# A change to a kernel

A Trainium2 kernel in Tile. Each change is traced through the code before it is run; then its result is given, and at the end why.

## The inputs

From the reference program:

~~~python
D_MODEL = 1024
BATCH = 1
SEQ = 512
DEPTH = 2
N_A_LAYERS = DEPTH // 2
N_B_LAYERS = DEPTH - N_A_LAYERS
SSM_EXPAND = 2
SSM_D_INNER = SSM_EXPAND * D_MODEL
SSM_HEAD_DIM = 64
SSM_HEADS = SSM_D_INNER // SSM_HEAD_DIM
SSM_GROUPS = 4
SSM_HEADS_PER_GROUP = SSM_HEADS // SSM_GROUPS
SSM_STATE = 128
SSM_CONV = 4
SSM_CHUNK = 128
SSM_CONV_DIM = SSM_D_INNER + 2 * SSM_GROUPS * SSM_STATE
SSM_IN_DIM = 2 * SSM_D_INNER + 2 * SSM_GROUPS * SSM_STATE + SSM_HEADS
SB_HEADS = 16
SB_HEAD_DIM = 64
SB_WIDTH = SB_HEADS * SB_HEAD_DIM
SB_BLOCK = 128
D_FF = 2816
FFN_CONV = 3
PLE_DIM = 256
NORM_EPS = 1e-6
SSM_NORM_EPS = 1e-5
kernel_name = "yoco_mamba2_stickbreak_hybrid"
~~~

The reference program's inputs, by name, type and shape:

~~~text
x: float32 [1, 512, 1024]
p: float32 [2, 1, 512, 256]
attn_norm: float32 [2, 1024]
ffn_norm: float32 [2, 1024]
ple_norm: float32 [2, 1024]
ssm_in_proj: float32 [1, 1024, 5152]
ssm_conv_w: float32 [1, 4, 3072]
ssm_conv_b: float32 [1, 3072]
ssm_dt_bias: float32 [1, 32]
ssm_a_log: float32 [1, 32]
ssm_d: float32 [1, 32]
ssm_norm: float32 [1, 2048]
ssm_out_proj: float32 [1, 2048, 1024]
kv_norm: float32 [1024]
w_kv: float32 [1024, 2048]
w_q: float32 [1, 1024, 1024]
w_o: float32 [1, 1024, 1024]
ffn_up: float32 [2, 1024, 5632]
ffn_conv_w: float32 [2, 3, 5632]
ffn_conv_b: float32 [2, 5632]
ffn_down: float32 [2, 2816, 1024]
ple_gate: float32 [2, 1024, 1024]
ple_proj: float32 [2, 256, 1024]
final_norm: float32 [1024]
~~~

## The kernel

This version passes the check below.

~~~python
from contextlib import ExitStack, nullcontext
from functools import partial
import numpy as np
import concourse.bass as bass
import concourse.tile as tile
from concourse import mybir
from concourse._compat import with_exitstack
F32 = mybir.dt.float32
F32R = mybir.dt.float32r
AF = mybir.ActivationFunctionType
ALU = mybir.AluOpType
P = 128
T = 512
NCH = 4
KD = 8
NG = 4
NHEAD = 32
PRI = 60
MASKED = -(2.0 ** 100)
def _plan():
    def full(name, kt, ms):
        return [(name, k, m) for m in ms for k in range(kt)]
    o = full("in", 8, list(range(32, 40)) + [16, 17, 18, 19, 20])
    for q in range(11):
        o += full("in", 8, [q, 21 + q])
    o += full("in", 8, range(11, 16))
    o += [("out", k, m) for m in range(3) for k in range(8)]
    o += [("out", k, m) for m in range(3) for k in range(8, 12)] + full("out", 12, [3])
    o += [("out", k, m) for m in range(4) for k in range(12, 16)]
    o += full("out", 16, range(4, 8))
    for i in "01":
        o += full("up" + i, 8, [f for j in range(22) for f in (j, 22 + j)])
        o += full("dn" + i, 22, range(8))
        o += full("pp" + i, 2, range(8))
        o += full("pg" + i, 8, range(8))
        if i == "0":
            o += full("q", 8, [0]) + full("k", 8, [0]) + full("v", 8, [0])
            o += full("q", 8, [1])
            for p in range(8):
                if p < 7:
                    o += full("k", 8, [p + 1]) + full("v", 8, [p + 1])
                if p < 6:
                    o += full("q", 8, [p + 2])
            o += full("o", 6, range(3)) + [("o", 6, m) for m in range(3)] + full("o", 7, [3, 4, 5])
            o += [("o", 7, m) for m in range(6)] + full("o", 8, [6, 7])
    assert len(o) % 8 == 0
    return o
PLAN = _plan()
NUNIT = len(PLAN) // 8
PRM = {}
_o = 0
for _n, _w in (
    ("fn0", 8), ("pn0", 8), ("an1", 8), ("fn1", 8), ("pn1", 8), ("kvn", 8), ("fin", 8),
    ("scw", 96), ("scb", 24), ("fcw0", 132), ("fcb0", 44), ("fcw1", 132), ("fcb1", 44),
    ("snw", 16), ("dsk", 16), ("dtb", 32), ("alog", 32),
):
    PRM[_n] = (_o, _o + _w)
    _o += _w
NPRM = _o
class Weights:
    def __init__(self, nc, pool, src, ahead=2):
        self.nc, self.pool, self.src, self.ahead = nc, pool, src, ahead
        self.units, self.made, self.pos, self.gains = {}, 0, 0, {}
    def make(self, u, between=None):
        nc = self.nc
        raw = self.pool.tile([P, 8, P], F32, tag="raw", name="raw", bufs=3)
        cuts = 2 if u < 1 else 1
        parts = [slice(c * 8 // cuts, (c + 1) * 8 // cuts) for c in range(cuts)]
        for c, part in enumerate(parts):
            nc.sync.dma_start(
                out=raw[:, part].rearrange("p k m -> p (k m)"),
                in_=self.src[u][:, c * KD * P // cuts:(c + 1) * KD * P // cuts],
            )
            if between:
                between()
        name = PLAN[8 * u][0]
        if name in self.gains:
            nc.gpsimd.tensor_tensor(
                out=raw, in0=raw, in1=self.gains[name].unsqueeze(2).to_broadcast([P, 8, P]), op=ALU.mult
            )
        hi = self.pool.tile([P, 8, P], F32R, tag="whi", name="whi", bufs=3)
        lo = self.pool.tile([P, 8, P], F32R, tag="wlo", name="wlo", bufs=3)
        for c, part in enumerate(parts):
            e = nc.gpsimd if u == 0 and c else nc.vector
            nc.scalar.copy(out=hi[:, part], in_=raw[:, part])
            e.tensor_tensor(out=lo[:, part], in0=raw[:, part], in1=hi[:, part].bitcast(F32), op=ALU.subtract)
        self.units[u] = (hi, lo)
    def next(self, what):
        assert PLAN[self.pos] == what, (PLAN[self.pos], what)
        u, i = divmod(self.pos, 8)
        while self.made < min(NUNIT, u + 1 + self.ahead):
            self.make(self.made)
            self.made += 1
        self.pos += 1
        hi, lo = self.units[u]
        return hi[:, i], lo[:, i]
@with_exitstack
def tile_yoco(ctx: ExitStack, tc: tile.TileContext, xT, pT, prm, cst, csb, wdt, wts, out, dbg=None):
    nc = tc.nc
    V, G, A, PE = nc.vector, nc.gpsimd, nc.scalar, nc.tensor
    const = ctx.enter_context(tc.tile_pool(name="const", bufs=1))
    wp = ctx.enter_context(tc.tile_pool(name="wp", bufs=3))
    sb = ctx.enter_context(tc.tile_pool(name="sb", bufs=1))
    dram = ctx.enter_context(tc.tile_pool(name="dram", bufs=1, space=bass.MemoryType.DRAM))
    ps = ctx.enter_context(tc.tile_pool(name="ps", bufs=1, space=bass.MemoryType.PSUM))
    ctx.enter_context(tc.manual_schedule(engines={mybir.EngineType.PE}))
    def H(dt=F32, shape=(P, T), name="h"):
        return sb.tile(list(shape), dt, tag="H", name=name, bufs=44)
    def S(tag, bufs, dt=F32, name=None):
        return sb.tile([P, T], dt, tag=tag, name=name or tag, bufs=bufs)
    def acc_bank(name="acc"):
        return ps.tile([P, T], F32, tag="acc", name=name, bufs=3)
    def aux_bank(name="aux"):
        return ps.tile([P, T], F32, tag="aux", name=name, bufs=5)
    wg = const.tile([P, KD + KD * NHEAD], F32, name="wg")
    nc.sync.dma_start(out=wg, in_=wdt)
    ga, wd = wg[:, 0:KD], wg[:, KD:].rearrange("p (k m) -> p k m", k=KD)
    wdr = const.tile([P, KD, 2 * NHEAD], F32R, name="wdr")
    A.copy(out=wdr[:, :, 0:NHEAD], in_=wd)
    V.tensor_tensor(
        out=wdr[:, :, NHEAD:], in0=wd, in1=wdr[:, :, 0:NHEAD].bitcast(F32), op=ALU.subtract
    )
    xt, xl = [], iter(range(KD))
    def load_x():
        for _ in range(KD // 2):
            x_k = sb.tile([P, T], F32, tag="X", name="x_k", bufs=8)
            nc.sync.dma_start(out=x_k, in_=xT[:, next(xl)])
            xt.append(x_k)
    wt = Weights(nc, wp, wts)
    wt.make(0, load_x)
    wt.made = 1
    pm = const.tile([P, NPRM], F32, name="pm")
    ct = const.tile([P, 288], F32, name="ct")
    ident, tri, id2 = ct[:, 0:128], ct[:, 128:256], ct[:, 256:288]
    onesr = const.tile([P, P], F32R, name="onesr")
    ones = onesr.bitcast(F32)
    mhalf = const.tile([P, 4], F32, name="mhalf")
    G.memset(mhalf, -0.5)
    def par(n):
        return pm[:, PRM[n][0]:PRM[n][1]]
    hi_act = [None]
    def split(src, gain=None, hi_eng="a", lo_eng="v", hi=None, lo=None):
        hi = hi or H(F32R, name="hi")
        lo = lo or H(F32R, name="lo")
        if gain is None:
            (A.copy if hi_eng == "a" else V.tensor_copy)(out=hi, in_=src)
            (V if lo_eng == "v" else G).tensor_tensor(out=lo, in0=src, in1=hi.bitcast(F32), op=ALU.subtract)
        else:
            if hi_eng == "a":
                hi_act[0] = A.activation(out=hi, in_=src, func=AF.Identity, scale=gain)
            else:
                V.tensor_scalar(out=hi, in0=src, scalar1=gain, scalar2=None, op0=ALU.mult)
            V.scalar_tensor_tensor(
                out=lo, in0=src, scalar=gain, in1=hi.bitcast(F32), op0=ALU.mult, op1=ALU.subtract
            )
        return hi, lo
    def product(acc, name, m, ks, rhs, start=True, stop=True, hooks=None):
        ks = list(ks)
        for n, k in enumerate(ks):
            if hooks and n in hooks:
                hooks[n]()
            wh, wl = wt.next((name, k, m))
            xh, xl = rhs[k]
            PE.matmul(acc, lhsT=wl, rhs=xh, start=start and n == 0, stop=False)
            PE.matmul(acc, lhsT=wh, rhs=xl, start=False, stop=False)
            PE.matmul(acc, lhsT=wh, rhs=xh, start=False, stop=stop and n == len(ks) - 1)
    class Norm:
        def __init__(self, n, eps, kt, late=False):
            self.n, self.eps, self.kt, self.k, self.r = n, eps, kt, 0, None
            self.late, self.acc = late, S("acc_sq", 1)
        def add(self, src, cuts=1):
            last = self.k == self.kt - 1
            t = self.acc if self.k == 0 else S("sq", 2)
            for c in range(cuts):
                cs = slice(c * T // cuts, (c + 1) * T // cuts)
                A.activation(out=t[:, cs], in_=src[:, cs], func=AF.Square)
            self.sq = t
            if self.k and not (last and self.late):
                G.tensor_tensor(out=self.acc, in0=self.acc, in1=t, op=ALU.add)
            self.k += 1
        def sums(self):
            pt = aux_bank("nsum")
            for n, a in enumerate([self.acc, self.sq] if self.late else [self.acc]):
                for c in range(NCH):
                    PE.matmul(
                        pt[:, c:c + 1], lhsT=a[:, c * P:(c + 1) * P], rhs=ones[:, 0:1],
                        start=n == 0 and c == 0, stop=n == int(self.late) and c == NCH - 1, skip_group_check=True,
                    )
            with tc.high_priority(offset=100):
                self.scales(pt)
        def scales(self, pt):
            ms = const.tile([P, NCH], F32, tag="ms", name="ms", bufs=2)
            V.tensor_scalar(
                out=ms, in0=pt[:, 0:NCH], scalar1=1.0 / self.n, scalar2=self.eps, op0=ALU.mult, op1=ALU.add
            )
            G.tensor_tensor(out=ms, in0=ms, in1=mhalf, op=ALU.pow)
            cut = [slice(c * P, (c + 1) * P) for c in range(NCH)]
            if self.late:
                self.dg = [S("dg", 2)]
                for c, cs in enumerate(cut):
                    if c % 2:
                        A.activation(out=self.dg[0][:, cs], in_=ident, func=AF.Identity, scale=ms[:, c:c + 1])
                    else:
                        V.tensor_scalar(
                            out=self.dg[0][:, cs], in0=ident, scalar1=ms[:, c:c + 1], scalar2=None, op0=ALU.mult
                        )
                return
            hi, lo = self.dg = S("dg", 2, F32R), S("dg", 2, F32R)
            for c, cs in enumerate(cut):
                V.tensor_scalar(out=hi[:, cs], in0=ident, scalar1=ms[:, c:c + 1], scalar2=None, op0=ALU.mult)
                V.scalar_tensor_tensor(
                    out=lo[:, cs], in0=ident, scalar=ms[:, c:c + 1], in1=hi[:, cs].bitcast(F32),
                    op0=ALU.mult, op1=ALU.subtract,
                )
        def spread(self):
            self.pr = aux_bank("nspr")
            for n, a in enumerate(self.dg):
                PE.matmul(
                    self.pr, lhsT=ones if self.late else onesr, rhs=a, start=n == 0, stop=n == len(self.dg) - 1
                )
            self.r = S("r", 2)
            A.copy(out=self.r, in_=self.pr)
    def residual(k, acc, norm, gain):
        V.tensor_tensor(out=xt[k], in0=acc, in1=xt[k], op=ALU.add)
        r = split(xt[k], gain)
        norm.add(xt[k])
        return r
    LO = [slice(0, 64), slice(64, 128)]
    n0 = Norm(1024, 1e-6, KD)
    xg = []
    for k in range(KD):
        xg.append(split(xt[k], ga[:, k:k + 1], hi_eng="va"[k % 2]))
    last_hi = hi_act[0]
    dt_ps = aux_bank()
    b0 = acc_bank()
    for k in range(KD):
        for i in range(2):
            PE.matmul(
                dt_ps[0:64], lhsT=wdr[:, k], rhs=xg[k][i], start=k == 0 and i == 0, stop=k == KD - 1 and i == 1,
            )
        product(b0, "in", 32, [k], xg, start=k == 0, stop=k == KD - 1)
    for k in range(KD):
        with tc.issue_after(last_hi.ins) if k > 2 else nullcontext():
            n0.add(xt[k])
    nc.sync.dma_start(out=ct, in_=cst)
    nc.sync.dma_start(out=pm, in_=prm)
    V.tensor_scalar(out=onesr, in0=ident, scalar1=0.0, scalar2=1.0, op0=ALU.mult, op1=ALU.add)
    for a in (par("scw"), par("scb")):
        V.tensor_scalar(out=a, in0=a, scalar1=0.5, scalar2=None, op0=ALU.mult)
    for i in "01":
        cw = par("fcw" + i).rearrange("p (j two k) -> p j two k", two=2, k=3)[:, :, 0]
        cb = par("fcb" + i).rearrange("p (j two) -> p j two", two=2)[:, :, 0]
        V.tensor_scalar(out=cw, in0=cw, scalar1=0.5, scalar2=None, op0=ALU.mult)
        V.tensor_scalar(out=cb, in0=cb, scalar1=0.5, scalar2=None, op0=ALU.mult)
    def conv(acc, r, w, b, taps, f):
        t = S("t", 2)
        V.tensor_tensor(out=t, in0=acc, in1=r, op=ALU.mult)
        c = S("c", 3)
        A.activation(
            out=c, in_=t, func=AF.Identity, scale=w[:, f * taps + taps - 1:f * taps + taps], bias=b[:, f:f + 1]
        )
        for s in range(1, taps):
            i = f * taps + taps - 1 - s
            V.scalar_tensor_tensor(
                out=c[:, s:], in0=t[:, :T - s], scalar=w[:, i:i + 1], in1=c[:, s:], op0=ALU.mult, op1=ALU.add
            )
        return c
    def xbc_ps(f, hooks=None):
        acc = acc_bank()
        product(acc, "in", 16 + f, range(KD), xg, hooks=hooks)
        return acc
    def xbc(f, acc=None):
        acc = acc or xbc_ps(f)
        with tc.high_priority(offset=PRI):
            return silu_conv(f, acc)
    def silu_conv(f, acc):
        c = conv(acc, n0.r, par("scw"), par("scb"), 4, f)
        th = S("th", 1)
        A.activation(out=th, in_=c, func=AF.Tanh)
        o = H(name="xbc") if f < 16 else sb.tile([P, T], F32, tag="X", name="bc", bufs=8)
        V.scalar_tensor_tensor(out=o, in0=th, scalar=1.0, in1=c, op0=ALU.add, op1=ALU.mult)
        return o
    b1 = xbc_ps(17)
    b2 = xbc_ps(18, hooks={0: n0.sums, 6: n0.spread})
    dtr = S("e", 3, name="dtr")
    with tc.high_priority(offset=200):
        V.tensor_tensor(out=dtr[0:64], in0=dt_ps[0:64], in1=n0.r[0:64], op=ALU.mult)
    bT = [xbc(16, b0), xbc(17, b1), xbc(18, b2)]
    tok = H(shape=(P, 4, P), name="tok")
    dt, acs, dst, esum = (tok[:, i] for i in range(4))
    tmp = S("d", 6, name="tmp").rearrange("p (i m) -> p i m", m=P)
    xd, u, sx, q_ = (tmp[:, i] for i in range(4))
    tm2 = S("d", 6, name="tm2").rearrange("p (i m) -> p i m", m=P)
    s2, mx, ea, adt = (tm2[:, i] for i in range(4))
    def dt_part1():
        pt = aux_bank()
        for c in range(NCH):
            PE.matmul(
                pt[:, c * 32:(c + 1) * 32], lhsT=dtr[0:64, c * P:(c + 1) * P], rhs=id2[0:64], start=True, stop=True
            )
        with tc.high_priority(offset=400):
            dt_chain(pt)
    def dt_chain(pt):
        V.tensor_tensor(
            out=xd.rearrange("p (c h) -> p c h", c=NCH), in0=pt[:, 0:P].rearrange("p (c h) -> p c h", c=NCH),
            in1=par("dtb").unsqueeze(1).to_broadcast([P, NCH, NHEAD]), op=ALU.add,
        )
        V.tensor_scalar(out=mx, in0=xd, scalar1=0.0, scalar2=None, op0=ALU.max)
        V.scalar_tensor_tensor(out=u, in0=mx, scalar=-2.0, in1=xd, op0=ALU.mult, op1=ALU.add)
        A.activation(out=u, in_=u, func=AF.Exp)
        V.tensor_scalar(out=sx, in0=u, scalar1=2.0, scalar2=None, op0=ALU.add)
        V.reciprocal(out=sx, in_=sx)
        V.tensor_tensor(out=sx, in0=sx, in1=u, op=ALU.mult)
        V.tensor_tensor(out=s2, in0=sx, in1=sx, op=ALU.mult)
        V.tensor_scalar(out=q_, in0=s2, scalar1=1.0 / 15, scalar2=None, op0=ALU.mult)
        for k in (13, 11, 9, 7, 5, 3):
            V.scalar_tensor_tensor(out=q_, in0=q_, scalar=1.0 / k, in1=s2, op0=ALU.add, op1=ALU.mult)
        V.scalar_tensor_tensor(out=q_, in0=q_, scalar=1.0, in1=sx, op0=ALU.add, op1=ALU.mult)
        V.scalar_tensor_tensor(out=dt, in0=q_, scalar=2.0, in1=mx, op0=ALU.mult, op1=ALU.add)
        A.activation(out=ea[:, 0:NHEAD], in_=par("alog"), func=AF.Exp)
        V.scalar_tensor_tensor(
            out=adt.rearrange("p (c h) -> p c h", c=NCH), in0=dt.rearrange("p (c h) -> p c h", c=NCH), scalar=-1.0,
            in1=ea[:, 0:NHEAD].unsqueeze(1).to_broadcast([P, NCH, NHEAD]), op0=ALU.mult, op1=ALU.mult,
        )
    def dt_part2():
        pa = aux_bank()
        PE.matmul(pa[:, 0:P], lhsT=tri, rhs=adt, start=True, stop=True)
        PE.matmul(pa[:, P:2 * P], lhsT=ones, rhs=adt, start=True, stop=True)
        V.tensor_copy(out=acs, in_=pa[:, 0:P])
        V.tensor_tensor(out=dst, in0=pa[:, P:2 * P], in1=acs, op=ALU.subtract)
        A.activation(out=dst, in_=dst, func=AF.Exp)
        A.activation(out=esum, in_=pa[:, P:2 * P], func=AF.Exp)
    rows = dram.tile([NHEAD, T], F32, name="rows")
    def dt_part3():
        pr = aux_bank()
        for c in range(NCH):
            PE.transpose(out=pr[0:NHEAD, c * P:(c + 1) * P], in_=acs[:, c * 32:(c + 1) * 32], identity=ident)
        rs = S("t", 2, name="rs")
        V.tensor_copy(out=rs[0:NHEAD], in_=pr[0:NHEAD])
        nc.sync.dma_start(out=rows, in_=rs[0:NHEAD])
    bT.append(xbc(19, xbc_ps(19, hooks={3: dt_part1})))
    cT = [xbc(20), xbc(21), xbc(22, xbc_ps(22, hooks={6: dt_part2})), xbc(23)]
    def heads(a, g):
        return lambda c: a[:, c * 32 + g * 8:c * 32 + g * 8 + 8].unsqueeze(2).to_broadcast([P, 8, 64])
    def v8(a):
        return a.rearrange("p (h d) -> p h d", h=8)
    xs = {}
    GRP, ROWS, PAIR = {}, {}, {}
    def grp_a(g):
        pcb = aux_bank("pcb")
        for c in range(NCH):
            cs = slice(c * P, (c + 1) * P)
            PE.matmul(pcb[:, cs], lhsT=bT[g][:, cs], rhs=cT[g][:, cs], start=True, stop=True)
        cb = H(name="cb")
        V.tensor_tensor(
            out=cb.rearrange("p (c l) -> p c l", c=NCH), in0=pcb.rearrange("p (c l) -> p c l", c=NCH),
            in1=tri.unsqueeze(1).to_broadcast([P, NCH, P]), op=ALU.mult,
        )
        pb = aux_bank("pb")
        for c in range(NCH - 1):
            PE.transpose(out=pb[:, c * P:(c + 1) * P], in_=bT[g][:, c * P:(c + 1) * P], identity=ident)
        btok = H(name="btok")
        A.copy(out=btok[:, 0:3 * P], in_=pb[:, 0:3 * P])
        GRP[g] = dict(cb=cb, btok=btok, xr=[], xrd=[], prev=[None])
    def grp_x(g, c):
        px = aux_bank("px")
        for j in range(4):
            PE.transpose(out=px[:, j * P:(j + 1) * P], in_=xs[4 * g + j][:, c * P:(c + 1) * P], identity=ident)
        x_c = H(name="xr")
        with tc.high_priority(offset=150):
            V.tensor_tensor(out=v8(x_c), in0=v8(px), in1=heads(dt, g)(c), op=ALU.mult)
            GRP[g]["xr"].append(x_c)
            if c < NCH - 1:
                xd_c = H(name="xrd")
                G.tensor_tensor(out=v8(xd_c), in0=v8(x_c), in1=heads(dst, g)(c), op=ALU.mult)
                GRP[g]["xrd"].append(xd_c)
    def grp_s(g, c):
        G_ = GRP[g]
        pst = aux_bank("pst")
        PE.matmul(pst, lhsT=G_["btok"][:, c * P:(c + 1) * P], rhs=G_["xrd"][c], start=True, stop=True)
        st = H(name="st")
        if c == 0:
            A.copy(out=st, in_=pst)
        else:
            G.tensor_tensor(out=v8(st), in0=v8(G_["prev"][c]), in1=heads(esum, g)(c), op=ALU.mult)
            V.tensor_tensor(out=st, in0=pst, in1=st, op=ALU.add)
        G_["prev"].append(st)
    def load_rows(q):
        ROWS[q] = []
        for h in (2 * q, 2 * q + 1):
            d = S("d", 6)
            nc.sync.dma_start(out=d, in_=rows[h:h + 1].to_broadcast([P, T]))
            ROWS[q].append(d)
    def pair_a(q):
        g, j = divmod(q, 4)
        cb = GRP[g]["cb"]
        mts = []
        e = S("e", 3)
        for i in range(2):
            h = 2 * q + i
            d = ROWS[q][i]
            A.activation(out=e[LO[i], P:], in_=d[LO[i], P:], func=AF.Exp)
            for c in range(NCH):
                cs = slice(c * P, (c + 1) * P)
                A.activation(
                    out=d[:, cs], in_=d[:, cs], func=AF.Relu, scale=-1.0, bias=acs[:, c * 32 + h:c * 32 + h + 1]
                )
            A.activation(out=d, in_=d, func=AF.Exp, scale=-1.0)
            (G if i else V).tensor_tensor(out=d, in0=d, in1=cb, op=ALU.mult)
            mts.append(d)
        PAIR[q] = (mts, e)
    def pair_b(q, sz):
        g, j = divmod(q, 4)
        mts, e = PAIR.pop(q)
        xr, prev = GRP[g]["xr"], GRP[g]["prev"]
        py = aux_bank("py")
        for c in range(NCH):
            for i in range(2):
                PE.matmul(
                    py[i * 64:(i + 1) * 64, c * P:(c + 1) * P], lhsT=xr[c][:, (2 * j + i) * 64:(2 * j + i + 1) * 64],
                    rhs=mts[i][:, c * P:(c + 1) * P], start=True, stop=True,
                )
        po = aux_bank("po")
        for c in range(1, NCH):
            cs = slice(c * P, (c + 1) * P)
            PE.matmul(po[:, cs], lhsT=prev[c][:, j * P:(j + 1) * P], rhs=cT[g][:, cs], start=True, stop=True)
        V.tensor_tensor(out=e[:, P:], in0=po[:, P:], in1=e[:, P:], op=ALU.mult)
        y = H(name="y")
        V.scalar_tensor_tensor(
            out=y, in0=xs[q], scalar=par("dsk")[:, q:q + 1], in1=py, op0=ALU.mult, op1=ALU.add
        )
        G.tensor_tensor(out=y[:, P:], in0=y[:, P:], in1=e[:, P:], op=ALU.add)
        V.scalar_tensor_tensor(out=y, in0=sz, scalar=0.5, in1=y, op0=ALU.mult, op1=ALU.mult)
        return y
    def z_tile(q, hooks=None):
        acc = acc_bank()
        product(acc, "in", q, range(KD), xg, hooks=hooks)
        t = S("t", 2)
        V.tensor_tensor(out=t, in0=acc, in1=n0.r, op=ALU.mult)
        th = S("th", 1)
        A.activation(out=th, in_=t, func=AF.Tanh, scale=0.5)
        o = H(name="sz")
        V.scalar_tensor_tensor(out=o, in0=th, scalar=1.0, in1=t, op0=ALU.add, op1=ALU.mult)
        return o
    gn = [None] * 16
    gts, gnorm = {}, {}
    def grp_norm(g):
        for j in range(4):
            f = 4 * g + j
            V.scalar_tensor_tensor(
                out=gts[f], in0=gts[f], scalar=par("snw")[:, f:f + 1], in1=gnorm[g].r, op0=ALU.mult, op1=ALU.mult
            )
            if dbg:
                dbg("g", f, gts[f])
            gn[f] = split(gts[f], hi=S("ot", 8, F32R) if f < 8 else None)
    for j in range(4):
        xs[j] = xbc(j, xbc_ps(j, hooks={0: dt_part3}) if j == 0 else None)
        if j == 1:
            load_rows(0)
            load_rows(1)
        if j == 2:
            grp_a(0)
    xs[4] = xbc(4)
    pair_a(0)
    szs = {}
    accs = []
    nrm = Norm(1024, 1e-6, KD)
    for q in range(16):
        g, j = divmod(q, 4)
        if j == 0:
            gnorm[g] = Norm(512, 1e-5, 4)
        if 0 < q < 15:
            load_rows(q + 1)
        hk = {1: gnorm[g - 1].sums, 7: gnorm[g - 1].spread} if j == 1 and g else None
        if j == 0:
            hk = {n: partial(grp_x, g, c) for c, n in enumerate((3, 4, 5, 6) if g else (4, 5, 6, 7))}
        if q < 11:
            szs[q] = z_tile(q, hooks=hk)
        elif q < 13:
            szs[2 * q - 11] = z_tile(2 * q - 11, hooks=hk)
        elif q == 13:
            szs[15] = z_tile(15, hooks=hk)
        else:
            accs.append(acc_bank())
            product(accs[-1], "out", q - 13, range(8), gn, stop=False)
        if j == 1 and g:
            grp_norm(g - 1)
        if q < 15:
            pair_a(q + 1)
        if j == 1 and g < 3:
            grp_a(g + 1)
        hx = {n: partial(grp_s, g, c) for c, n in enumerate((1, 3, 5) if g else (3, 5, 7))} if j == 0 else None
        if q < 11:
            xs[q + 5] = xbc(q + 5, xbc_ps(q + 5, hooks=hx))
        elif q < 13:
            szs[2 * q - 10] = z_tile(2 * q - 10, hooks=hx)
        gts[q] = pair_b(q, szs.pop(q))
        gnorm[g].add(gts[q])
        if q == 13:
            accs.append(acc_bank())
            product(accs[-1], "out", 0, range(8), gn, stop=False)
    for k in range(KD):
        xt[k] = sb.tile([P, T], F32, tag="X", name="x_k", bufs=8)
        nc.sync.dma_start(out=xt[k], in_=xT[:, k])
    product(accs[0], "out", 0, range(8, 12), gn, start=False, stop=False)
    product(accs[1], "out", 1, range(8, 12), gn, start=False, stop=False)
    product(accs[2], "out", 2, range(8, 12), gn, start=False, stop=False, hooks={0: gnorm[3].sums})
    accs.append(aux_bank("acc3"))
    product(accs[3], "out", 3, range(12), gn, stop=False, hooks={2: gnorm[3].spread})
    grp_norm(3)
    xg = []
    def res_out(m, acc):
        xg.append(residual(m, acc, nrm, par("fn0")[:, m:m + 1]))
        if dbg:
            dbg("x1", m, xt[m])
    for m in range(4):
        product(accs[m], "out", m, range(12, 16), gn, start=False)
        res_out(m, accs[m])
    for m in range(4, KD):
        acc = acc_bank()
        product(acc, "out", m, range(16), gn)
        res_out(m, acc)
    def layer_tail(i, xg, nrm, nrm_next, next_split):
        h, cs, wait = [], [], []
        def glu(acc, f):
            cs.append(conv(acc, nrm.r, par(f"fcw{i}"), par(f"fcb{i}"), 3, f))
            if f % 2:
                c0, c1 = cs[-2:]
                th = S("th", 1)
                A.activation(out=th, in_=c0, func=AF.Tanh)
                V.scalar_tensor_tensor(out=th, in0=th, scalar=1.0, in1=c0, op0=ALU.add, op1=ALU.mult)
                hf = S("d", 6, name="hf")
                G.tensor_tensor(out=hf, in0=th, in1=c1, op=ALU.mult)
                h.append(split(hf))
        for f in range(44):
            acc = acc_bank()
            m = f // 2 + 22 * (f % 2)
            product(acc, f"up{i}", m, range(KD), xg, hooks={0: {7: nrm.sums}, 1: {6: nrm.spread}}.get(f))
            wait.append((acc, f))
            if f >= 1:
                for a_ in wait:
                    glu(*a_)
                wait = []
        nrm = Norm(1024, 1e-6, KD)
        pk = []
        for k in range(2):
            p_k = S("e", 3, name="p_k") if k else S("t", 2, name="p_k")
            nc.sync.dma_start(out=p_k, in_=pT[i][:, k])
            hi, lo = S("d", 6, F32R, name="ph"), S("d", 6, F32R, name="pl")
            A.copy(out=hi, in_=p_k)
            V.tensor_tensor(out=lo, in0=p_k, in1=hi.bitcast(F32), op=ALU.subtract)
            pk.append((hi, lo))
        xg = []
        for m in range(KD):
            acc = acc_bank()
            product(acc, f"dn{i}", m, range(22), h)
            xg.append(residual(m, acc, nrm, par(f"pn{i}")[:, m:m + 1]))
            if dbg:
                dbg(f"xf{i}", m, xt[m])
        pp = []
        for m in range(KD):
            acc = acc_bank()
            product(acc, f"pp{i}", m, range(2), pk)
            pp_m = H(name="pp")
            A.copy(out=pp_m, in_=acc)
            pp.append(pp_m)
        nrm.sums()
        res = []
        for m in range(KD):
            acc = acc_bank()
            product(acc, f"pg{i}", m, range(KD), xg, hooks={6: nrm.spread} if m == 0 else None)
            t = S("t", 2)
            cuts = 1 if next_split or m < KD - 1 else 2
            for c in range(cuts):
                cs = slice(c * T // cuts, (c + 1) * T // cuts)
                V.tensor_tensor(out=t[:, cs], in0=acc[:, cs], in1=nrm.r[:, cs], op=ALU.mult)
                A.activation(out=t[:, cs], in_=t[:, cs], func=AF.Tanh, scale=0.5)
            for c in range(cuts):
                cs = slice(c * T // cuts, (c + 1) * T // cuts)
                V.scalar_tensor_tensor(
                    out=t[:, cs], in0=t[:, cs], scalar=1.0, in1=pp[m][:, cs], op0=ALU.add, op1=ALU.mult
                )
                V.scalar_tensor_tensor(
                    out=xt[m][:, cs], in0=t[:, cs], scalar=0.5, in1=xt[m][:, cs], op0=ALU.mult, op1=ALU.add
                )
            if next_split:
                res.append(split(xt[m]))
            nrm_next.add(xt[m], cuts)
            if not next_split:
                res.append(H(name="xo"))
                A.activation(out=res[m], in_=xt[m], func=AF.Identity, scale=par("fin")[:, m:m + 1])
            if dbg:
                dbg(f"xp{i}", m, xt[m])
        return res
    n_kv = Norm(1024, 1e-6, KD)
    wt.gains = {"q": par("an1"), "k": par("kvn"), "v": par("kvn")}
    xg = layer_tail(0, xg, nrm, n_kv, True)
    cbt = S("d", 6, name="cbt")
    nc.sync.dma_start(out=cbt, in_=csb)
    cr = H(F32R, name="cr")
    A.copy(out=cr, in_=cbt)
    ntri, nones, mask = cr[:, 0:128], cr[:, 128:256], cr[:, 256:512]
    identr = const.tile([P, P], F32R, name="identr")
    A.copy(out=identr, in_=ident)
    qs, ks, vs = {}, {}, {}
    def proj(name, m, hooks=None):
        acc = acc_bank()
        product(acc, name, m, range(KD), xg, hooks=hooks)
        return acc
    def q_split(p, acc):
        t = S("t", 2)
        V.scalar_tensor_tensor(out=t, in0=acc, scalar=0.125, in1=n_kv.r, op0=ALU.mult, op1=ALU.mult)
        qs[p] = []
        for i in range(2):
            me, ot = LO[i], LO[1 - i]
            qh, ql = H(F32R, name="qh"), H(F32R, name="ql")
            V.tensor_copy(out=qh[me], in_=t[me])
            V.tensor_copy(out=qh[ot], in_=t[me])
            V.tensor_tensor(out=ql[me], in0=t[me], in1=qh[me].bitcast(F32), op=ALU.subtract)
            V.tensor_copy(out=ql[ot], in_=ql[me].bitcast(F32))
            qs[p].append((qh, ql))
    def k_split(p, acc):
        t = S("t", 2)
        V.tensor_tensor(out=t, in0=acc, in1=n_kv.r, op=ALU.mult)
        ks[p] = []
        for i in range(2):
            me, ot = LO[i], LO[1 - i]
            kk = H(F32R, name="kk")
            V.tensor_copy(out=kk[me], in_=t[me])
            V.tensor_tensor(out=kk[ot], in0=t[me], in1=kk[me].bitcast(F32), op=ALU.subtract)
            ks[p].append(kk)
    def v_evac(p, acc):
        t = S("t", 2, name="v")
        V.tensor_tensor(out=t, in0=acc, in1=n_kv.r, op=ALU.mult)
        vs[p] = t
    def v_split(p):
        t = vs[p]
        pv = acc_bank("pv")
        for c in range(NCH):
            PE.transpose(out=pv[:, c * P:(c + 1) * P], in_=t[:, c * P:(c + 1) * P], identity=ident)
        pv4 = pv.rearrange("p (c i d) -> p c i d", c=NCH, i=2)
        vs[p] = []
        for i in range(2):
            vv = H(F32R, shape=(P, NCH, 2, 64), name="vv")
            A.copy(out=vv[:, :, 0], in_=pv4[:, :, i])
            V.tensor_tensor(out=vv[:, :, 1], in0=pv4[:, :, i], in1=vv[:, :, 0].bitcast(F32), op=ALU.subtract)
            vs[p].append(vv)
    PARTS = [[(0, 2, 0), (1, 2, 256)], [(0, 3, 0), (0, 1, 128)], [(1, 3, 0), (1, 1, 128)], [(0, 0, 0)], [(1, 0, 0)]]
    def scores(p, parts):
        z = aux_bank("z")
        for n, (i, b, c0) in enumerate(parts):
            w = T - b * P
            for m in range(2):
                PE.matmul(
                    z[:, c0:c0 + w], lhsT=ks[p][i][:, b * P:(b + 1) * P], rhs=qs[p][i][m][:, b * P:],
                    start=n == 0 and m == 0, stop=False, skip_group_check=True,
                )
        cols = [c0 for _, _, c0 in parts]
        if len(cols) == 1:
            PE.matmul(z[:, 0:P], lhsT=identr, rhs=mask[:, 0:P], start=False, stop=True, skip_group_check=True)
        else:
            zz = z.rearrange("p (a b) -> p a b", b=cols[1])[:, 0:2, 0:P]
            PE.matmul(
                zz, lhsT=identr, rhs=mask.rearrange("p (a b) -> p a b", b=P),
                start=False, stop=True, skip_group_check=True,
            )
        return z
    def att_a(p):
        zs, es, sp = [], [], []
        for n, parts in enumerate(PARTS):
            z = scores(p, parts)
            e = S("d", 6, name="e") if n < 3 else S("c", 3, name="e")
            A.activation(out=e, in_=z, func=AF.Abs)
            last = A.activation(out=e, in_=e, func=AF.Exp, scale=-1.0)
            zs.append(z)
            es.append(e)
        with tc.issue_after(last.ins):
            for z, e in zip(zs, es):
                ln = A.activation(out=e, in_=e, func=AF.Ln, bias=1.0)
        for z, e in zip(zs, es):
            V.scalar_tensor_tensor(out=e, in0=z, scalar=0.0, in1=e, op0=ALU.max, op1=ALU.add)
            hi, lo = H(F32R, name="sh"), H(F32R, name="sl")
            V.tensor_copy(out=hi, in_=e)
            G.tensor_tensor(out=lo, in0=e, in1=hi.bitcast(F32), op=ALU.subtract)
            sp.append((hi, lo))
        return zs, sp, ln
    def att_b(p, zs, sp, ln):
        s2, sa, sc = sp[0], sp[1], sp[2]
        more = {
            1: [(384, 512, sa, 0), (256, 512, s2, 0)],
            0: [(128, 256, sa, 0), (384, 512, sc, 0)],
            2: [(384, 512, sc, 0), (256, 512, s2, 256)],
            3: [(128, 512, sa, 128), (256, 512, s2, 0), (384, 512, sa, 0)],
            4: [(128, 512, sc, 128), (256, 512, s2, 256), (384, 512, sc, 0)],
        }
        ws = {}
        for n in (1, 0, 2, 3, 4):
            z = zs[n]
            mm = [(z, ntri, s_) for s_ in sp[n]]
            for c0, c1, t_, f0 in more[n]:
                mm += [(z[:, c0:c1], nones, s_[:, f0:f0 + c1 - c0]) for s_ in t_]
            for k, (o_, l_, r_) in enumerate(mm):
                PE.matmul(o_, lhsT=l_, rhs=r_, start=False, stop=k == len(mm) - 1, skip_group_check=True)
            w = S("c", 3, name="w")
            with tc.issue_after(ln.ins):
                A.activation(out=w, in_=z, func=AF.Exp)
            hi, lo = H(F32R, name="wh"), H(F32R, name="wl")
            V.tensor_copy(out=hi, in_=w)
            (V if n > 2 else G).tensor_tensor(out=lo, in0=w, in1=hi.bitcast(F32), op=ALU.subtract)
            ws[n] = (hi, lo)
        return ws
    o_t = []
    def att_c(p, ws, bank=acc_bank):
        ot = S("e", 3)
        for i in range(2):
            po = bank("pav")
            mm = []
            for b, t_, f0 in ((0, ws[3 + i], 0), (1, ws[1 + i], 128), (2, ws[0], i * 256), (3, ws[1 + i], 0)):
                mm += [(po[:, b * P:], vs[p][i][:, b], s_[:, f0:f0 + T - b * P]) for s_ in t_]
            for n, (o_, l_, r_) in enumerate(mm):
                PE.matmul(
                    o_, lhsT=l_.rearrange("p a d -> p (a d)"), rhs=r_, start=n == 0, stop=n == len(mm) - 1,
                )
            tp = S("th", 1, name="tp")
            with tc.high_priority(offset=300):
                A.copy(out=tp[0:64], in_=po[64:128])
                V.tensor_tensor(out=ot[LO[i]], in0=po[0:64], in1=tp[0:64], op=ALU.add)
        if dbg:
            dbg("o", p, ot)
        o_t.append(split(ot, hi_eng="v", lo_eng="g" if p < 7 else "v", lo=S("ot", 8, F32R)))
    qa = proj("q", 0)
    ka = proj("k", 0, hooks={2: n_kv.sums})
    va = proj("v", 0, hooks={1: n_kv.spread})
    q_split(0, qa)
    k_split(0, ka)
    v_evac(0, va)
    qa = proj("q", 1)
    v_split(0)
    q_split(1, qa)
    ws = None
    for p in range(8):
        zz = att_a(p)
        if p:
            att_c(p - 1, ws)
        if p < 7:
            kp = proj("k", p + 1)
            with tc.high_priority(offset=200):
                k_split(p + 1, kp)
            vp = proj("v", p + 1)
            with tc.high_priority(offset=200):
                v_evac(p + 1, vp)
        if p == 7:
            for m in (1, 2):
                accs.append(acc_bank())
                product(accs[m], "o", m, range(6), o_t, stop=False)
        ws = att_b(p, *zz)
        if p < 7:
            v_split(p + 1)
        if p < 6:
            q_split(p + 2, proj("q", p + 2))
        if p == 6:
            accs = [acc_bank()]
            product(accs[0], "o", 0, range(6), o_t, stop=False)
    for m in range(3):
        product(accs[m], "o", m, [6], o_t, start=False, stop=False)
    for m in (3, 4):
        accs.append(aux_bank("acc_o"))
        product(accs[m], "o", m, range(7), o_t, stop=False)
    att_c(7, ws, aux_bank)
    accs.append(aux_bank("acc_o"))
    product(accs[5], "o", 5, range(7), o_t, stop=False)
    nrm = Norm(1024, 1e-6, KD)
    xg = []
    for m in range(KD):
        if m < 6:
            acc = accs[m]
            product(acc, "o", m, [7], o_t, start=False)
        else:
            acc = acc_bank()
            product(acc, "o", m, range(KD), o_t)
        xg.append(residual(m, acc, nrm, par("fn1")[:, m:m + 1]))
        if dbg:
            dbg("x4", m, xt[m])
    n_f = Norm(1024, 1e-6, KD, late=True)
    xo = layer_tail(1, xg, nrm, n_f, False)
    n_f.sums()
    n_f.spread()
    for k in range(KD):
        g = k in (1, 4, 6)
        (G if g else V).tensor_tensor(out=xo[k], in0=xo[k], in1=n_f.r if g else n_f.pr, op=ALU.mult)
        nc.sync.dma_start(out=out[:, k], in_=xo[k])
def _feat(v):
    return np.ascontiguousarray(v.reshape(-1, P, *v.shape[1:]).swapaxes(0, 1)).reshape(P, -1)
def _layout(i):
    a = {k: np.asarray(v) for k, v in i.items()}
    d = {}
    d["xT"] = np.ascontiguousarray(a["x"][0].T.reshape(KD, P, T).transpose(1, 0, 2))
    d["pT"] = np.ascontiguousarray(a["p"][:, 0].transpose(0, 2, 1).reshape(2, 2, P, T).transpose(0, 2, 1, 3))
    up_order = [o for j in range(22) for o in (j, 22 + j)]
    cols = []
    for l in range(2):
        cols += [_feat(a["attn_norm"][l])] if l else []
        cols += [_feat(a["ffn_norm"][l]), _feat(a["ple_norm"][l])]
    cols += [_feat(a["kv_norm"]), _feat(a["final_norm"])]
    cols += [_feat(a["ssm_conv_w"][0].T), _feat(a["ssm_conv_b"][0])]
    for l in range(2):
        cw = a["ffn_conv_w"][l].T.reshape(44, P, 3)[up_order].reshape(-1, 3)
        cb = a["ffn_conv_b"][l].reshape(44, P)[up_order].reshape(-1)
        cols += [_feat(cw), _feat(cb)]
    cols += [_feat(a["ssm_norm"][0]), _feat(np.repeat(a["ssm_d"][0], 64))]
    cols += [np.broadcast_to(a["ssm_dt_bias"][0], (P, 32)), np.broadcast_to(a["ssm_a_log"][0], (P, 32))]
    d["prm"] = np.ascontiguousarray(np.concatenate(cols, axis=1))
    r = np.arange(P)
    ident = np.eye(P, dtype=np.float32)
    tri = (r[:, None] <= r[None, :]).astype(np.float32)
    id2 = ((r[:, None] % 32 == np.arange(32)[None, :]) & (r[:, None] < 64)).astype(np.float32)
    d["cst"] = np.concatenate([ident, tri, id2], axis=1)
    ntri = -(r[:, None] >= r[None, :]).astype(np.float32)
    mask = np.where(r[:, None] >= r[None, :], np.float32(MASKED), np.float32(0.0)).astype(np.float32)
    d["csb"] = np.concatenate([ntri, -np.ones((P, P), np.float32), mask, mask], axis=1)
    w = a["ssm_in_proj"][0]
    d["wdt"] = np.concatenate([_feat(a["attn_norm"][0]), _feat(w[:, 5120:])], axis=1)
    mats = {
        "in": w[:, :5120],
        "out": a["ssm_out_proj"][0], "q": a["w_q"][0], "k": a["w_kv"][:, :1024], "v": a["w_kv"][:, 1024:],
        "o": a["w_o"][0],
    }
    for l in range(2):
        mats[f"up{l}"], mats[f"dn{l}"] = a["ffn_up"][l], a["ffn_down"][l]
        mats[f"pg{l}"], mats[f"pp{l}"] = a["ple_gate"][l], a["ple_proj"][l]
    wts = np.empty((NUNIT, P, 8, P), np.float32)
    for n, (name, k, m) in enumerate(PLAN):
        wts[n // 8, :, n % 8] = mats[name][k * P:(k + 1) * P, m * P:(m + 1) * P]
    d["wts"] = wts.reshape(NUNIT, P, 8 * P)
    return d
_ORDER = ["xT", "pT", "prm", "cst", "csb", "wdt", "wts"]
def kernel(**inputs):
    import concourse.bacc as _bacc
    import concourse.tile as _tile
    from concourse.bass_utils import run_bass_kernel_spmd as _run
    lay = _layout(inputs)
    nc = _bacc.Bacc("TRN2", target_bir_lowering=False, num_devices=1)
    arrays, args = {}, []
    for name in _ORDER:
        arrays[f"in_{name}"] = lay[name]
        args.append(nc.dram_tensor(f"in_{name}", lay[name].shape, F32, kind="ExternalInput").ap())
    args.append(nc.dram_tensor("out_0", (P, KD, T), F32, kind="ExternalOutput").ap())
    with _tile.TileContext(nc) as tc:
        tile_yoco(tc, *args)
    r = _run(nc, [arrays], core_ids=[0])
    got = np.asarray(r.results[0]["out_0"])
    return np.ascontiguousarray(got.transpose(2, 1, 0).reshape(1, T, KD * P))
~~~

## The check

Each version is built for the chip and then run in the instruction-level simulator with its race detector on. The run must end, and the outputs must be finite and agree with the reference within bounds. A version can fail by a data race, a semaphore race, a deadlock, NaN or inf, wrong values, a read of memory that it has not written, or a refusal by the build. The simulator fills memory that was never written with NaN and refuses most reads of bytes that still belong to an earlier tile. Tile gives a tile its slot at its first write; tiles of one tag take their slots in the order in which the code first writes them, while other ready work may be reordered; a deadlock over slots is found when the kernel is built. The race detector takes semaphore waits and drains, with what follows from them, as order. Queue order serves between TensorE's matmuls and transposes, except in the row-tile case below; on another engine it does not order a compute instruction's write after an earlier compute instruction's read, whatever the distance. It also counts as data races, when nothing orders them, two engines on one PSUM bank and 32-partition quadrant, reads included; two matmuls from different row tiles of one tiling mode into one bank and quadrant; and two Pool instructions in which different Q7 cores both read or both write the same 16 partitions, the cores being counted from each operand's start partition. A wait on an engine's compute instruction covers its earlier compute instructions. Most reads of SBUF or PSUM bytes last written under another tensor's name are refused, padding included.

## Change 1, to the kernel above

~~~diff
--- before.py
+++ after.py
@@ -58,7 +58,8 @@
     _o += _w
 NPRM = _o
 class Weights:
-    def __init__(self, nc, pool, src, ahead=2):
+    def __init__(self, tc, pool, src, ahead=2):
+        self.tc, nc = tc, tc.nc
         self.nc, self.pool, self.src, self.ahead = nc, pool, src, ahead
         self.units, self.made, self.pos, self.gains = {}, 0, 0, {}
     def make(self, u, between=None):
@@ -82,8 +83,9 @@
         lo = self.pool.tile([P, 8, P], F32R, tag="wlo", name="wlo", bufs=3)
         for c, part in enumerate(parts):
             e = nc.gpsimd if u == 0 and c else nc.vector
-            nc.scalar.copy(out=hi[:, part], in_=raw[:, part])
-            e.tensor_tensor(out=lo[:, part], in0=raw[:, part], in1=hi[:, part].bitcast(F32), op=ALU.subtract)
+            with self.tc.high_priority(offset=120) if name == "in" and u > 2 else nullcontext():
+                nc.scalar.copy(out=hi[:, part], in_=raw[:, part])
+                e.tensor_tensor(out=lo[:, part], in0=raw[:, part], in1=hi[:, part].bitcast(F32), op=ALU.subtract)
         self.units[u] = (hi, lo)
     def next(self, what):
         assert PLAN[self.pos] == what, (PLAN[self.pos], what)
@@ -126,7 +128,7 @@
             x_k = sb.tile([P, T], F32, tag="X", name="x_k", bufs=8)
             nc.sync.dma_start(out=x_k, in_=xT[:, next(xl)])
             xt.append(x_k)
-    wt = Weights(nc, wp, wts)
+    wt = Weights(tc, wp, wts)
     wt.make(0, load_x)
     wt.made = 1
     pm = const.tile([P, NPRM], F32, name="pm")
@@ -273,12 +275,13 @@
         acc = acc or xbc_ps(f)
         with tc.high_priority(offset=PRI):
             return silu_conv(f, acc)
+    conv_end = []
     def silu_conv(f, acc):
         c = conv(acc, n0.r, par("scw"), par("scb"), 4, f)
         th = S("th", 1)
-        A.activation(out=th, in_=c, func=AF.Tanh)
+        at = A.activation(out=th, in_=c, func=AF.Tanh)
         o = H(name="xbc") if f < 16 else sb.tile([P, T], F32, tag="X", name="bc", bufs=8)
-        V.scalar_tensor_tensor(out=o, in0=th, scalar=1.0, in1=c, op0=ALU.add, op1=ALU.mult)
+        conv_end[:] = [at, V.scalar_tensor_tensor(out=o, in0=th, scalar=1.0, in1=c, op0=ALU.add, op1=ALU.mult)]
         return o
     b1 = xbc_ps(17)
     b2 = xbc_ps(18, hooks={0: n0.sums, 6: n0.spread})
@@ -460,10 +463,14 @@
             load_rows(1)
         if j == 2:
             grp_a(0)
+    with tc.issue_after(conv_end[0].ins), tc.issue_after(conv_end[1].ins):
+        pair_a(0)
     xs[4] = xbc(4)
-    pair_a(0)
     szs = {}
     accs = []
+    def do_pair(q):
+        gts[q] = pair_b(q, szs.pop(q))
+        gnorm[q // 4].add(gts[q])
     nrm = Norm(1024, 1e-6, KD)
     for q in range(16):
         g, j = divmod(q, 4)
@@ -483,22 +490,24 @@
         else:
             accs.append(acc_bank())
             product(accs[-1], "out", q - 13, range(8), gn, stop=False)
+        if 0 < q < 14:
+            do_pair(q - 1)
         if j == 1 and g:
             grp_norm(g - 1)
         if q < 15:
             pair_a(q + 1)
         if j == 1 and g < 3:
             grp_a(g + 1)
-        hx = {n: partial(grp_s, g, c) for c, n in enumerate((1, 3, 5) if g else (3, 5, 7))} if j == 0 else None
+        hx = {n: partial(grp_s, g, c) for c, n in enumerate((3, 5, 7))} if j == 0 else None
         if q < 11:
             xs[q + 5] = xbc(q + 5, xbc_ps(q + 5, hooks=hx))
         elif q < 13:
             szs[2 * q - 10] = z_tile(2 * q - 10, hooks=hx)
-        gts[q] = pair_b(q, szs.pop(q))
-        gnorm[g].add(gts[q])
         if q == 13:
             accs.append(acc_bank())
             product(accs[-1], "out", 0, range(8), gn, stop=False)
+        if q > 12:
+            do_pair(q)
     for k in range(KD):
         xt[k] = sb.tile([P, T], F32, tag="X", name="x_k", bufs=8)
         nc.sync.dma_start(out=xt[k], in_=xT[:, k])
~~~

### Trace

1. The diff, hunk by hunk.
 - `Weights.__init__` takes `tc` and stores `self.tc` and `self.nc`.
 - `make` wraps the hi copy and lo subtract in `high_priority(offset=120)` for "in" units above 2. Tags `raw`, `whi`, `wlo`.
 - The call becomes `Weights(tc, wp, wts)`.
 - `silu_conv` keeps its last ACT and DVE instructions in `conv_end`.
 - `pair_a(0)` moves before `xbc(4)`, under two nested `issue_after`. Tags `d`, `e`.
 - `do_pair` holds `pair_b` and `gnorm.add`.
 - For q = 1..13, `do_pair(q - 1)` runs right after the z tile. The `grp_s` hooks become (3, 5, 7) for all groups. `do_pair(q)` runs at the end for q > 12. Tags `H` (44), `aux` (5), `acc_sq` (1), `d` (6), `e` (3).

2. Are names and priorities sound? `self.tc, nc = tc, tc.nc` precedes `self.nc = nc`; `name` is assigned before the wrapped block; `nullcontext` is imported. Priority alters only the choice among ready work, and `whi`/`wlo` first writes keep code order. Closed.

3. Can the nested `issue_after` make a cycle? `conv_end` then holds the tanh and final multiply of `xs[3]`. Neither needs anything from `pair_a(0)`. `GRP[0]` was made at j == 2 and `ROWS[0]` at j == 1, so the moved reads have writers. Closed.

4. Is every pair done once, with its inputs? Trips 1..13 give pairs 0..12, and trips 13, 14, 15 give 13, 14, 15. `szs[10]` exists at q = 11, `szs[12]` from q = 11, `szs[14]` from q = 12. `gnorm[0].sums` runs in `z_tile(5)`, after `do_pair(3)` in trip 4. PLAN order is untouched, since `pair_b` takes no weights.

5. Tags `d` and `e`. At the top of trip q, pairs q-1 and q hold four `d` slots and `load_rows(q + 1)` takes two: 6 of 6. `e` holds at most pairs q-1, q and q+1: 3 of 3. `acc_sq`: `gnorm[1].acc` is first written in `do_pair(4)`, after the `sums` of `gnorm[0]`. These fit.

6. Tag `H`, 44 slots. Now the z tile of trip q is first written before y of pair q-1, and at j == 0 the new group's `xr`/`xrd` come before the old group's last pair. Does that still fit?
 Trip 8, before the hooks: xg 16, tok 1, gn lo 4, xs[7..12] 6, gts 4..6 3, sz7 1, group 1 xr 4 and st 3, cb2 and btok2 2, total 40. `grp_x(2, 0)` and `(2, 1)` bring 44. xr for c = 2 and 3 wait, their `px` holding two aux banks. PE goes on to pair 7: py and po make four banks of 5. Its matmuls need no new H tile and free 7 slots. Closed for trip 8.

7. Trip 10: `z_tile(10)` then `do_pair(9)`. Before y9: xg 16, tok 1, gn lo 8 (after `grp_norm(1)` in trip 9; hi is in `ot` for f < 8), xs[9..14] 6, gts8 1, sz9 and sz10 2, group 2 xr and st 7, cb3 and btok3 2, cb2 1. That is 44, and y9 would be the 45th. cb2 leaves with `pair_a(11)`, which comes later in the code but needs no H tile; its rows and its `e` fit by step 5. So y9 gets a slot. Then xs[9] and sz9 leave (42) and xs[15] enters (43).

8. Trip 11: `szs[11]` is written first, making 44. The list: xg 16 (needed until `z_tile(15)`), tok 1, gn lo 8 (first read by "out" in trip 13), xs[10..15] 6, gts 8 and 9 2, sz10 and sz11 2, group 2 xr 4 and st 3 (needed by pair 11), cb3 1 (until `pair_a(15)`), btok3 1 (until `grp_s(3, ·)` in trip 12). Sum 44. Now `y = H(name="y")` for pair 10 is the 45th. In the earlier version y10 came before sz11, at exactly 44, which agrees with `bufs=44`.

9. Can any of the 44 leave without y10?
 - xs[10] and sz10 are read by the writes of y10 itself. sz11 and xs[11] wait for y11, which is behind.
 - gts 8 and 9 leave only after `grp_norm(2)` in trip 13.
 - cb2 is already gone, so step 7's escape does not repeat.
 - Group 2's xr would leave after pair 11's py matmuls, in trip 12.

10. Does PE reach pair 11? PE is under `manual_schedule`, so it keeps code order. Aux banks: py10 stays held, because its reader is the write of y10. po10 is freed by the multiply into `e`. PE does `z_tile(12)`, whose sz12 waits behind y10, while its acc is freed into `t`. Then comes `z_tile(13)` with `grp_x(3, 0..3)` at hooks 3 to 6: four `px` banks. Each `px` is freed only by writing `x_c = H(name="xr")`, which needs an H slot. py10 + 4 px = 5 of 5. `pair_b(11)` then asks for `aux_bank("py")`, a sixth, before its matmuls.

11. The cycle: y10 needs an H slot; the next to leave is an xr of group 2, after py11; py11 needs an aux bank; the banks are held by py10 (needs y10) and px0..px3 (need H slots). The `grp_s(3, ·)` calls that would free btok3 lie in `z_tile(14)`, behind pair 11 on PE. Priorities cannot help, since no H slot is free to hand out and first writes keep code order.

12. Remaining places. Later `grp_s` hooks only delay st, which is still written before `pair_b(4g)`. The end of trip 13, with `accs` taking two banks, keeps its order. No operand changes memory or engine.

13. Weighing: the H/aux cycle is a matter of counts and does not depend on timing. Nothing else found fails before it. The forecast is that the slot deadlock will be found while the kernel is being built, around pair 10.

Verdict before the run: it deadlocks (chance of passing: 6 in 100).

### Result

The version deadlocked.

~~~text
DeadlockException: Deadlock detected!
Tile x_k_2976 (needed by I-2977, InstDMACopy from kernel.py::513) is waiting for a slot of tag 'X' of pool 'sb' (bufs=8); all of that tag's slots are held by bc_545, bc_587, x_k_2964, x_k_2966, x_k_2968, x_k_2970, x_k_2972, x_k_2974.
Tile d_2671 (needed by I-2672, InstDMACopy from kernel.py::395) is waiting for a slot of tag 'd' (without tag= or offset=, a tile's tag is its name) of pool 'sb' (bufs=6); all of that tag's slots are held by d_2275, d_2277, d_2394, d_2396, d_2509, d_2511.
Tile e_2605 (needed by I-2606, InstActivation from kernel.py::405) is waiting for a slot of tag 'e' (without tag= or offset=, a tile's tag is its name) of pool 'sb' (bufs=3); all of that tag's slots are held by e_2205, e_2337, e_2456.
Tile y_2449 (needed by I-2450, InstTensorScalarPtr from kernel.py::432) is waiting for a slot of tag 'H' of pool 'sb' (bufs=44); all of that tag's slots are held by btok_2231, cb_2225, hi_107, hi_111, hi_115, hi_119, hi_123, hi_127, hi_131, hi_135, lo_108, lo_112, lo_116, lo_120, lo_124, lo_128, lo_132, lo_136, lo_1608, lo_1613, lo_1618, lo_1623, lo_2187, lo_2192, lo_2197, lo_2202, st_2064, st_2074, st_2085, sz_2314, sz_2433, tok_344, xbc_1694, xbc_1813, xbc_1932, xbc_2100, xbc_2273, xbc_2392, xr_1960, xr_1972, xr_1984, xr_1996, y_2180, y_2330.
Tile py_2584 (needed by I-2585, InstMatmult from kernel.py::422) is waiting for a slot of tag 'aux' of pool 'ps' (bufs=5); all of that tag's slots are held by px_2529, px_2541, px_2553, px_2565, py_2435.
Tile th_2580 (needed by I-2581, InstActivation from kernel.py::444) is waiting for a slot of tag 'th' (without tag= or offset=, a tile's tag is its name) of pool 'sb' (bufs=1); all of that tag's slots are held by th_2504.
Tile whi_2678 (needed by I-2680, InstTensorCopy from kernel.py::87) is waiting for a slot of tag 'whi' (without tag= or offset=, a tile's tag is its name) of pool 'wp' (bufs=3); all of that tag's slots are held by whi_2474, whi_2516, whi_2623.
[cut]
~~~

## Trying a fix

Step 8 found this fault: `y_2449` is pair 10's 45th H tile, with `sz_2433` the 44th; step 10 gives `py_2584` behind `py_2435` and four px. Pair 10 must precede `z_tile(11)` and pair 11 `z_tile(13)`, so deferral stops after pair 9.

~~~diff
--- before.py
+++ after.py
@@ -491,5 +491,5 @@
             accs.append(acc_bank())
             product(accs[-1], "out", q - 13, range(8), gn, stop=False)
-        if 0 < q < 14:
+        if 0 < q < 11:
             do_pair(q - 1)
         if j == 1 and g:
@@ -507,5 +507,5 @@
             accs.append(acc_bank())
             product(accs[-1], "out", 0, range(8), gn, stop=False)
-        if q > 12:
+        if q > 9:
             do_pair(q)
     for k in range(KD):
~~~

Pairs 0 to 9 stay deferred; 10 to 15 end their own trips. After xs[15] enters, 43 H slots are held, so y10 takes the 44th and frees two. sz11 and sz12 refill them; py11 then frees four xr. y12 finds 44 held, but `z_tile(15)` needs no y12 and releases xg. A 45th buffer would not fit beside the printed tiles. The remaining risk is a race that the deadlock hid, through the new priorities. Chance of passing: 85 in 100.

The patched version passed the check.

The run confirms that with pairs 10 to 12 back at the ends of their trips the build finds no deadlock and the check passes; the patched version was not run on a chip. It cures the fault and gives up the deferral of those three pairs. "Pair 10 must precede `z_tile(11)`" is too strong: by count, moving pair 11 alone ahead of `z_tile(13)` would let py11 free slots for y10. That pair 11 must precede `z_tile(13)` is too strong as well: once pair 10 precedes `z_tile(11)`, the write of y10 releases py10, so by count py11 gets the fifth aux bank beside the four px and its matmuls free four xr. No run tried either.

## Why change 1 failed

The rule comes from the check's text: tiles of one tag get their slots at their first writes, in code order, so a consumer's output queued behind another tile of its tag cannot overtake it. Before the change, pair 10 wrote its `y` and released `xs[10]` and sz10 before `z_tile(11)` wrote its H tile, and pair 11's matmuls preceded the four `px` banks on PE.

On a chip. The build stops while the instructions are being ordered, so no program exists and nothing reaches a chip.

The trace in hindsight. The forecast of a deadlock was right, and steps 8, 10 and 11 decided it. The result bears out step 7: y_2330, pair 9's tile, is among the holders, so it did get a slot. Step 12 is false in "`accs` taking two banks": trip 13 appends one, at `if q == 13:`, and trips 14 and 15 append one each. It is also false in "keeps its order": the diff moves pair 13 from before the `if q == 13:` block to `do_pair(q)` after it, so it now follows the "out" product. The forecast rested on neither, and the patched version keeps that later place and passes. The waits on `X`, `d`, `e`, `th` and `whi` in the message are likely consequences of the stalled pair.

To carry over. When a change moves a consumer behind the next producer of the same tag, recount that tag at each trip that fills it, and follow what must be freed through the engine that keeps code order and the PSUM banks it needs.
